# A change to a kernel

A Trainium2 kernel in raw Bass. Each change is traced through the code before it is run; then its result is given, and at the end why.

## The inputs

From the reference program:

~~~python
D_MODEL = 1024
BATCH = 1
SEQ = 256
DEPTH = 1
PLE_DIM = 256
BRANCH_WIDTH = D_MODEL // 2
N_BRANCH = 3
FOX_HEAD_DIM = 64
FOX_HEADS = BRANCH_WIDTH // FOX_HEAD_DIM
FOX_WIDTH = FOX_HEADS * FOX_HEAD_DIM
FOX_BLOCK = 128
SC_WIDTH = BRANCH_WIDTH
SC_KERNEL = 3
DN_HEAD_DIM = 128
DN_HEADS = BRANCH_WIDTH // DN_HEAD_DIM
DN_WIDTH = DN_HEADS * DN_HEAD_DIM
DN_CONV = 4
DN_CHUNK = 64
D_FF = 128 * ((8 * D_MODEL // 3 + 127) // 128)
FFN_CONV = 3
EPS = 1e-6
IN_SIZES = (3 * FOX_WIDTH, FOX_HEADS, 3 * SC_WIDTH, 3 * DN_WIDTH, DN_HEADS, DN_HEADS, DN_WIDTH, N_BRANCH * D_MODEL)
IN_WIDTH = sum(IN_SIZES)
DEPTH_2 = 2
CHUNK = 64
N_EVEN = (DEPTH_2 + 1) // 2
N_ODD = DEPTH_2 // 2
RMS_EPS = 1e-6
DIFF_HEADS = 4
DIFF_HEAD_DIM = 64
DIFF_V_DIM = 2 * DIFF_HEAD_DIM
DIFF_WIDTH = DIFF_HEADS * DIFF_V_DIM
Q_BLOCK = 128
POOL_WINDOWS = (2, 4, 8, 16)
POOL_GROUPS = len(POOL_WINDOWS)
POOL_WIDTH = D_MODEL // 2
POOL_GROUP_DIM = POOL_WIDTH // POOL_GROUPS
GLA_HEADS = 4
def setup_inputs(seed=0):
    out = dict(first_inputs(seed))
    for name, value in second_inputs(seed + 1).items():
        if name != "x":
            out[name + "_2"] = value
    return out
def setup_inputs(seed=0):
    import zlib
    import numpy as np
    out = dict(_drawn_inputs(seed))
    spreads = {}
    factors = {'fox_q_gain': 8.0,
     'fox_k_gain': 8.0,
     'dn_norm_gain': 6.541,
     'g_ffn': 3.455,
     'g_ple': 200.0,
     'norm_ffn_2': 2.971,
     'norm_final_2': 22.958,
     'ab_lambda_2': 5.118,
     'ab_subln_2': 31.518,
     'gla_b_gk_2': 3.81,
     'gla_norm_2': 200.0,
     'pool_scale_2': 6.47}
    for name, (base, spread) in spreads.items():
        noise = np.random.default_rng([zlib.crc32(name.encode()), seed]).standard_normal(out[name].shape)
        drawn = base * np.exp(spread * noise) if base else spread * noise
        out[name] = jnp.asarray(drawn.astype(out[name].dtype))
    for name, factor in factors.items():
        out[name] = (out[name] * factor).astype(out[name].dtype)
    return out
~~~

## The kernel

This version passes the check below. Parts that the changes do not touch are left out, as marked.

~~~python
import math
from contextlib import ExitStack
import concourse.bass as bass
from concourse import mybir
P = 128
ALU = mybir.AluOpType
ACT = mybir.ActivationFunctionType
AX = mybir.AxisListType
F32 = mybir.dt.float32
F32R = mybir.dt.float32r
UNIT = 2048
RAW = 3
# ... lines 13 to 17 left out
def build(nc, a):
    T, D = a["x"].shape[1:]
    TT = T // P
    KD = D // P
    FH, FD = a["b_fox_f"].shape[1], a["fox_q_gain"].shape[1]
# ... lines 23 to 32 left out
    NCH = T // CH
# ... lines 34 to 47 left out
    NSM = FH + 2 * DH
# ... lines 49 to 52 left out
    def add(kind, src, act, needs, groups, **more):
        free = [(g, taken[g]) for g in groups if more.get("first", True)]
        units.append(dict(kind=kind, src=src, act=act, needs=needs, free=free, **more))
# ... lines 56 to 60 left out
        before = [u for u in units if u["kind"] in "CB"]
        bank = 5 if before and before[-1]["kind"] == "C" and before[-1]["bank"] == 4 else 4
# ... lines 63 to 65 left out
    def units_t(w, c0, act, g, needs):
        return [add("T", rows_by_tile(w, 512 * h, 512, c0, 512), act, needs, [f"g{g}"], bank=2 * g,
# ... lines 68 to 76 left out
    def product(u, *then):
        order.append(("mm", u, 0))
        flush()
        order.append(("mm", u, 1))
# ... lines 81 to 85 left out
    def weave(fill, mixed):
        pending = []
        halves_ = [(u, part, then) for u, *then in fill for part in range(2)]
        scale, credit, done = len(halves_) / sum(n for n, _ in mixed), 0.0, 0
        def put(u, part, then):
            order.append(("mm", u, part))
# ... lines 92 to 109 left out
        for n, s in mixed:
# ... lines 111 to 137 left out
    step("norm", 0, [("x_in0", 16), ("x_in1", 16)])
    h_ready = [("norm_lo", KD)]
    for j in range(3):
        us = units_t(w_in, o_fox + 512 * j, "h", j % 2, h_ready)
        product(us[0])
        product(us[1], ("fox_qkv", j, us[-1], after(f"g{j % 2}")))
        if j == 0:
            step("load_params")
    flush()
    step("params")
    fill = []
    convs = {}
    for e in range(3 * DW // 256):
        u = unit_c(w_in, o_dn + 256 * e, "h", h_ready)
        convs["dn", e] = len(convs)
        fill.append((u, ("dn", e, convs["dn", e], u)))
    for e in range(BT // 2):
        for part in (1, 2, 0):
            u = unit_c(w_in, o_sc + part * SW + 256 * e, "h", h_ready)
# ... lines 157 to 163 stand in the diff
    def branch(n, g, need):
        bank, groups = (4, ["c4", "c5"]) if n < NB - 1 else (2 * g, [f"g{g}"])
        u = unit_b(a["w_branch"][0][n], 512 * g, "a", BT * n, [(need, 2)], bank, groups)
        return (u, ("merge", n, g, 0, u), ("merge", n, g, 1, u))
    fill = []
    for e in range(DW // 256):
        u = unit_c(w_in, o_z + 256 * e, "h", h_ready)
        fill.append((u, ("z", e, u)))
    products = {1: (0, 0), 3: (0, 1), 5: (1, 0), 8: (1, 1)}
    for e in range(NB * D // 256):
        if e == 8:
            early = len(fill)
        u = unit_c(w_in, o_gate + 256 * e, "h", h_ready)
        fill.append((u, ("gate", e, u)))
        if e in products:
            fill.append(branch(*products[e], ("fox_lo", "sc_lo")[products[e][0]]))
    mixed = [(0, ("dn_square",)), (0, ("dn_cum",)), (2, ("dn_unit",)), (1, ("dn_scale",))]
    for t in range(TT):
        mixed += [(4 if t == 0 else 1, ("dn_tok", t)), (1, ("dn_decay", t)), (1, ("dn_kk", t)), (2, ("dn_x0", t))]
    for l in range(1, 6):
        mixed += [(0.5, ("dn_y", 0, l)), (0, ("dn_y", 1, l)), (0.5, ("dn_z", 0, l)), (0, ("dn_z", 1, l))]
    mixed += [(1, ("dn_sol", 0)), (0, ("dn_sol", 1))]
    weave(fill[:early], mixed)
    mixed = []
    for c in range(NCH):
        mixed += [(1, ("dn_new", c)), (1, ("dn_state", c))]
        if c % 2:
            mixed += [(0, ("dn_sum", c // 2))]
    mixed += [(0, ("dn_out", 0)), (3, ("dn_out", 1))]
    weave(fill[early:], mixed)
# ... lines 194 to 207 left out
    step("norm", 1, [after("g0"), after("g1")])
    downs = {}
    NF = UPT // 2
    for c in range(NF + 1):
        if c < NF:
            for part in range(2):
                u = unit_c(a["w_up"][0], DFF * part + 256 * c, "h", [("norm_lo", 2 * KD)])
# ... lines 215 to 231 left out
    step("norm", 2, [after("g0"), after("g1")])
    u = out_product(a["w_ple_gate"][0], "h", [("norm_lo", 3 * KD)])
# ... lines 234 to 236 left out
    step("norm", 3, [("ple_added", t + 1) for t in range(TT)])
    h_ready = [("norm_lo", 4 * KD)]
# ... lines 239 to 248 left out
    mixed = list(attention(1))
    flush()
    weave(fill[:2], mixed[:7])
    weave(fill[2:], mixed[7:])
# ... lines 253 to 264 left out
    def squared_relu_part(i, norm):
        step("norm", norm, [after("g0"), after("g1")])
        n, rows_of = DFF2 // 256, {}
        for c in range(n + 1):
            if c < n:
                u = unit_c(a["ffn_w1_2"][i], 256 * c, "h", [("norm_lo", (norm + 1) * KD)])
# ... lines 271 to 286 left out
    step("norm", 5, [after("g0"), after("g1")])
    h_ready = [("norm_lo", 6 * KD)]
# ... lines 289 to 301 left out
    mixed = [(1, ("gla_pairs", 0))]
    for l in range(6):
        mixed += [(0, ("gla_arg", l)), (1, ("gla_mask", l)), (0, ("gla_mul", l)), (1, ("gla_pairs", l + 1))]
    mixed += [(0, ("gla_decay",)), (0.5, ("gla_mask", 6)), (0, ("gla_k",)), (1, ("gla_ktok",))]
    weave(fill, mixed)
# ... lines 307 to 316 left out
    step("mm", us[0], 0)
    step("mm", us[0], 1)
# ... lines 319 to 326 left out
    for s, nxt in ((i, order[i:]) for i, s in enumerate(order) if s[0] == "norm"):
        fresh[next(n[1] for n in nxt if n[0] == "mm")] = order[s][1]
# ... lines 329 to 331 left out
    with ctx:
# ... lines 333 to 335 left out
        def sem(name):
            if name not in sems:
                sems[name] = ctx.enter_context(nc.semaphore(name))
            return sems[name]
# ... lines 340 to 342 left out
        hhi = sb("hhi", [P, KD, T], F32R)
        hlo = sb("hlo", [P, KD, T], F32R)
        ahi = sb("ahi", [P, 3 * BT, T], F32R)
        alo = sb("alo", [P, 3 * BT, T], F32R)
        xs = sb("xs", [P, TT, D])
        x = sb("xres", [P, TT, D])
        ps = ctx.enter_context(nc.psum_tensor("ps", [P, 8, 512], F32))
        ident = sb("ident", [P, P])
# ... lines 351 to 359 left out
        bias16 = sb("bias16", [P, NSM])
        alog = sb("alog", [P, DH])
        SMALL = KD * (NSM + GR)
# ... lines 363 to 365 left out
        zz = sb("zz", [P, 4, TT, NSM])
        eps = sb("eps", [P, 1])
        warm = sb("warm", [P, 1])
        gcol0 = sb("gcol0", [P, KD])
        beta = sb("beta", [P, TT, DH])
        gg = sb("gg", [P, TT, DH])
        gx = sb("gx", [P, TT, 2, DH])
        gcol = sb("gcol", [P, TT, DH])
        gt = sb("gt", [P, TT, DH, 2])
        nmax = sb("nmax", [P, 2, 4])
        rsum = sb("rsum", [P, 2, 4])
        lamw = sb("lamw", [P, 8])
        conv = sb("conv", [P, 2, 2, PAD + T])
        cy = sb("cy", [P, 2, 2, T])
        diag = cy[:, 0, 0, :].rearrange("p (t n) -> p t n", t=TT)
        ARENA = nc.sbuf_bytes_remaining // 4 - 16
        arena = sb("arena", [P, ARENA])
        def view(base, n):
            assert base + n <= ARENA, (base, n, ARENA)
            return arena[:, base:base + n]
        def tiles(ap):
            return ap.rearrange("p (c t) -> p c t", t=T)
        def by(ap, n):
# ... lines 389 to 394 stand in the diff
        dnT = tiles(view(0, 3072))
        kcT = dnT[:, 2 * DH:3 * DH, :]
        gates = tiles(view(3072, 6144))
        fqkv = view(3072, 3072).rearrange("p (t n) -> p t n", t=TT)
        fT = tiles(view(6144, 2048))
        S2 = view(8192, 1024).rearrange("p (b n) -> p b n", b=2)
        PT2 = view(9216, 1024).rearrange("p (b n) -> p b n", b=2)
        fcum = view(10240, 2048).rearrange("p (t h j) -> p t h j", t=TT, h=FH)
        fbias = xs[:, :, :].rearrange("p t n -> p (t n)").rearrange("p (h j) -> p h j", h=FH)
        dsq = view(10240, 2048)
        kdec, rhsk, vb, qkT = [view(9216 + 1024 * i, 1024).rearrange("p (t h d) -> p t h d", t=TT, h=DH)
                               for i in range(4)]
        late_gates = [view(7168 + 512 * i, 512) for i in range(4)]
        own_ = [view(13312 + 512 * i, 512) for i in range(4)]
        DT = by(own_[3], DH)
        flat = [cy[:, i, :, :].rearrange("p a t -> p (a t)") for i in range(2)]
        X, XT, LT, Bl, Y = [[by(one, DH), by(two, DH)] for one, two in
                            zip(own_[0:3] + flat, late_gates + [own_[3]])]
        zT = xs[:, 0, :].rearrange("p (c t) -> p c t", t=T)
        S = by(xs[:, 1, 0:512], DH)
        EG = [by(xs[:, 1, 512:1024], DH), S]
        mg = gates[:, 0:KD, :]
# ... lines 417 to 425 left out
        pu, p1, p2, p3, p4 = [view(6656 + 1088 * i, 4 * (W0 + T)).rearrange("p (g t) -> p g t", g=4)
# ... lines 427 to 448 left out
        gy = view(6144, 1024).rearrange("p (c t) -> p c t", c=KD)
# ... lines 450 to 457 left out
        param("g_ffn", as_rows(a["g_ffn"][0], "(k p) -> k p"), 0, KD)
        param("g_ple", as_rows(a["g_ple"][0], "(k p) -> k p"), 0, KD)
        param("norm_mix", as_rows(a["norm_mix_2"], "i (k p) -> (i k) p"), 0, 2 * KD)
        param("norm_ffn", as_rows(a["norm_ffn_2"], "i (k p) -> (i k) p"), 0, 2 * KD)
        param("gla_norm", as_rows(a["gla_norm_2"][0], "h (k p) -> (h k) p"), 0, KD)
# ... lines 463 to 478 left out
        gains = [None, ("g_ffn", 0), ("g_ple", 0), ("norm_mix", 0), ("norm_ffn", 0),
                 ("norm_mix", KD), ("norm_ffn", KD)]
# ... lines 481 to 488 left out
        att = [dict(q=fT[:, 0:4, :], k=fT[:, 4:8, :], S=S2, PT=PT2), dict(q=qkf[:, 0:4, :], k=qkf[:, 4:8, :], S=S2b, PT=PT2b)]
# ... lines 490 to 510 left out
        def _(pool):
# ... lines 512 to 516 left out
            then(pool.memset(ident[:, :], 0.0))
            then(pool.affine_select(out=ident[:, :], in_=ident[:, :], compare_op=ALU.not_equal, fill=1.0,
# ... lines 519 to 521 left out
            made["ident"] = n[0]
# ... lines 523 to 553 left out
            E_ = W0 + T
# ... lines 555 to 564 left out
            for g, w in enumerate(POOLS):
                pool.tensor_tensor(pfix[:, g, :], sums[g][:, g, W0:W0 + 16], inv[:, g, :], ALU.mult)
                chained(pool.tensor_scalar(pr[:, g, 16:T], sums[g][:, g, W0 + 16:E_], 1.0 / w, None, ALU.mult))
            pool.tensor_tensor(pr[:, :, 16:T], pr[:, :, 16:T], pu[:, :, W0 + 16:E_], ALU.subtract)
            pool.tensor_tensor(pr[:, :, 0:16], pfix, pu[:, :, W0:W0 + 16], ALU.subtract).then_inc(sem("pool_r"), 1)
        @block.scalar
        def _(act):
# ... lines 572 to 585 left out
            def split_high(u):
# ... lines 587 to 589 left out
                act.activation(whi[:, u % SPLIT, :], raw[:, u % RAW, :], ACT.Copy).then_inc(sem("hi_done"), 1)
            def load_params():
# ... lines 592 to 603 left out
                act.dma_start(bias16[:, FH + DH:NSM], a["dn_dt_bias"][0].partition_broadcast(P))\
# ... lines 605 to 608 left out
                act.dma_start(wsm[0][:, :, 0:FH], rows_by_tile(w_in, 0, D, o_f, FH)).then_inc(sem("params_in"), 16)
                act.dma_start(wsm[0][:, :, FH:NSM], rows_by_tile(w_in, 0, D, o_b, 2 * DH)).then_inc(sem("params_in"), 16)
            def norm(i, waits):
# ... lines 612 to 615 left out
                    act.activation(ss[:, t, 0:1], ss[:, t, 0:1], ACT.Sqrt, scale=1.0 / D, bias=eps[:, :])\
                       .then_inc(sem("root_out"), 1)
                if i == 0:
                    split_high(0)
                for k in range(KD):
                    act.wait_ge(sem("norm_turned"), KD // 2 * i + k // 2 + 1)
                    if i == 0 and k == 0:
                        act.wait_ge(sem("gcol0_done"), 1)
                    act.activation(hhi[:, k, :], ps[:, bank0[i] + k // 2, (k % 2) * T:(k % 2 + 1) * T], ACT.Copy,
                                   scale=gain(i, k)).then_inc(sem("norm_hi"), 1)
                if i == 0:
                    split_high(1)
                if i == 4:
                    act.dma_start(bgk, a["gla_b_gk_2"]).then_inc(sem("gla_par"), 16)
                    act.dma_start(wgu, a["gla_w_gk_up_2"][0]).then_inc(sem("gla_par"), 16)
            def params():
                act.wait_ge(sem("constants"), made["all"])
                act.wait_ge(sem("params_in"), 16 * n_par)
# ... lines 634 to 643 stand in the diff
            def fox_qkv(j, u, freed):
                act.wait_ge(sem("unit_done"), u + 1)
                g = j % 2
                for t in range(TT):
                    ins = act.activation(fqkv[:, t, 512 * j:512 * (j + 1)], ps[:, 2 * g + t, :], ACT.Copy)
                ins.then_inc(sem(f"g{g}"), 1)
            def sc(e, part, j, u):
                act.wait_ge(sem("unit_done"), u + 1)
                out = cy[:, e % 2, :, :]
                if part == 1:
                    act.activation(out, tiles(ps[:, units[u]["bank"], :]), ACT.Copy).then_inc(took(u)[0], 1)
                if part == 0:
                    act.wait_ge(*took(u))
                    act.activation(ahi[:, BT + 2 * e:BT + 2 * e + 2, :], out, ACT.Copy).then_inc(sem("sc_hi"), 1)
            def conv_copy(j, u):
                act.wait_ge(sem("unit_done"), u + 1)
                if j >= 2:
                    act.wait_ge(sem("conv_read"), j - 1)
                act.activation(conv[:, j % 2, :, PAD:PAD + T], tiles(ps[:, units[u]["bank"], :]), ACT.Copy)\
                   .then_inc(took(u)[0], 1)
            def dn(e, j, u):
                conv_copy(j, u)
            def fox_turn(t):
                for b in range(2):
                    act.wait_ge(sem("fox_turned"), 2 * t + b + 1)
                    act.activation(fT[:, 4 * b:4 * b + 4, t * P:(t + 1) * P], by(ps[:, 2 * t + b, :], 4), ACT.Copy,
                                   scale=col("fox_gain", b)).then_inc(sem("fox_T"), 1)
            def fox_cum(t):
                for b in range(2):
                    act.wait_ge(sem("fox_cummed"), 2 * t + b + 1)
                    act.activation(fbias[:, 4 * b:4 * b + 4, t * P:(t + 1) * P], by(ps[:, 2 * t + b, :], 4), ACT.Copy,
# ... lines 675 to 684 left out
            def att_turn(w, g):
# ... lines 686 to 689 left out
                act.activation(att[w]["PT"][:, g % 2, 0:k], ps[:, 6 + g % 2, 0:k], ACT.Copy)\
                   .then_inc(sem(f"att{w}_PT"), 1)
            def fox_out():
                act.wait_ge(sem("att0_used"), 6)
                for b in range(2):
                    act.activation(ahi[:, 2 * b:2 * b + 2, :], tiles(ps[:, b, :]), ACT.Copy)\
# ... lines 696 to 698 left out
                act.activation(zT[:, 2 * e:2 * e + 2, :], tiles(ps[:, units[u]["bank"], :]), ACT.Silu)\
# ... lines 700 to 702 left out
                act.activation(gates[:, 2 * e:2 * e + 2, :], tiles(ps[:, units[u]["bank"], :]), ACT.Sigmoid)\
# ... lines 704 to 712 left out
            def dn_x0(t):
                act.wait_ge(sem("dn_x0_turned"), t + 1)
                act.activation(X[t], by(ps[:, 6, :], DH), ACT.Copy).then_inc(sem("dn_X"), 1)
            def dn_y(t, l):
                act.wait_ge(sem("dn_BX"), 2 * (l - 1) + t + 1)
                act.activation(Y[t], by(ps[:, 7 - t, :], DH), ACT.Copy).then_inc(sem("dn_Y"), 1)
            def dn_sol(t):
                act.wait_ge(sem("dn_solved"), 2 * t + 2)
                act.activation(kcT[:, :, t * P:(t + 1) * P], by(ps[:, 7, :], DH), ACT.Copy)\
# ... lines 722 to 730 left out
            def dn_out(t):
                act.wait_ge(sem("dn_y2"), t + 1)
                act.activation(ahi[:, 2 * BT:3 * BT, t * P:(t + 1) * P], XT[0], ACT.Copy).then_inc(sem("dn_hi"), 1)
            def merge(n_, g, b, u):
                if n_ == NB - 1:
                    s = slice(4 * g + 2 * b, 4 * g + 2 * b + 2)
                    act.wait_ge(sem("merged"), 2 * g + b + 1)
                    act.activation(hhi[:, s, :], mg[:, s, :], ACT.Copy).then_inc(sem("merged_hi"), 1)
            def up(c, part, u):
                conv_copy(len(convs) + 2 * c + part, u)
            def glu(c, down):
# ... lines 742 to 747 left out
                act.activation(ahi[:, s:s + 2, :], cy[:, 1, :, :], ACT.Copy).then_inc(sem("glu_hi"), 1)
# ... lines 749 to 755 left out
            def ple_p():
                act.wait_ge(sem("p_turned"), 1)
                act.activation(ahi[:, 4:6, :], tiles(ps[:, 6, :]), ACT.Copy).then_inc(sem("ple_hi"), 1)
            def ab_qk(e, u):
                act.wait_ge(sem("unit_done"), u + 1)
                act.wait_ge(sem("ple_added"), TT)
                act.activation(qkf[:, 2 * e:2 * e + 2, :], tiles(ps[:, units[u]["bank"], :]), ACT.Copy,
# ... lines 763 to 766 left out
            def ab_v(u):
                act.wait_ge(sem("unit_done"), u + 1)
                for t in range(TT):
                    ins = act.activation(vtok[:, t, :], ps[:, t, :], ACT.Copy)
                ins.then_inc(sem("g0"), 1)
            def pool_u(e, u):
                act.wait_ge(sem("unit_done"), u + 1)
                act.wait_ge(sem("pool_zero"), 1)
                act.activation(pu[:, 2 * e:2 * e + 2, W0:W0 + T], tiles(ps[:, units[u]["bank"], :]), ACT.Copy)\
# ... lines 776 to 779 left out
            def pool_mm():
                act.wait_ge(sem("pool_y"), 1)
                act.activation(ahi[:, 4:8, :], pr, ACT.Copy).then_inc(sem("pool_hi"), 1)
# ... lines 783 to 785 left out
            def ab_turn(b):
                act.wait_ge(sem("ab_oturned"), b + 1)
                act.activation(ahi[:, 0:4, b * P:(b + 1) * P], by(ps[:, 6 + b, :], 4), ACT.Copy,
# ... lines 789 to 793 left out
                act.activation(cy[:, i % 2, :, :], tiles(ps[:, units[u]["bank"], :]), ACT.Relu)\
                   .then_inc(took(u)[0], 1)
            def relu2_split(i, c, down):
# ... lines 797 to 800 left out
                act.activation(ahi[:, s:s + 2, :], cy[:, i % 2, :, :], ACT.Copy).then_inc(sem("relu2_hi"), 1)
            def gla_low():
                act.wait_ge(sem("gla_lowed"), 1)
                act.activation(gkT[0:GR, :], ps[0:GR, 6, 0:T], ACT.Copy).then_inc(sem("gla_gkT"), 1)
# ... lines 805 to 809 left out
            def gla_qk(e, u):
                act.wait_ge(sem("unit_done"), u + 1)
                act.activation(gqT[:, 2 * e:2 * e + 2, :], tiles(ps[:, units[u]["bank"], :]), ACT.Copy,
                               scale=(GK // GH) ** -0.5 if e < GK // 256 else 1.0).then_inc(took(u)[0], 1)
            def gla_cum():
                for b in range(2):
                    act.wait_ge(sem("gla_cummed"), b + 1)
                    act.activation(bcum[:, 2 * b:2 * b + 2, :], tiles(ps[:, 6 + b, :]), ACT.Copy,
# ... lines 818 to 825 left out
            def gla_ktok():
                for b in range(2):
                    act.wait_ge(sem("gla_kturned"), b + 1)
                    act.activation(kdt[:, 4 * b:4 * b + 4, :], by(ps[:, 6 + b, :], 4), ACT.Copy)\
                       .then_inc(sem("gla_kdt"), 1)
            def gla_v(u):
                for t in range(TT):
                    act.wait_ge(sem("half_done") if t == 0 else sem("unit_done"), u + 1)
                    act.activation(vg[:, t, :].rearrange("p (b n) -> p b n", b=2), ps[:, 2 * t:2 * t + 2, :],
                                   ACT.Copy).then_inc(sem(f"g{t}"), 1)
            def gla_g(e, u):
                act.wait_ge(sem("unit_done"), u + 1)
                act.activation(sgT[:, 2 * e:2 * e + 2, :], tiles(ps[:, units[u]["bank"], :]), ACT.Silu)\
# ... lines 839 to 843 left out
            def gla_turn(t):
                for b in range(2):
                    act.wait_ge(sem("gla_y"), 2 * t + b + 1)
                    act.activation(ahi[:, 4 * b:4 * b + 4, t * P:(t + 1) * P], gy[:, 4 * b:4 * b + 4, :],
                                   ACT.Copy).then_inc(sem("gla_hi"), 1)
# ... lines 849 to 852 left out
                    act.wait_ge(sem(waits[t][0]), waits[t][1])
                    square_sums([(xs[:, t, :], x[:, t, :], ss[:, t, 0:1])])
                    act.activation(ss[:, t, 0:1], ss[:, t, 0:1], ACT.Sqrt, scale=1.0 / D, bias=eps[:, :])\
                       .then_inc(sem("root_out"), 1)
            def fox_norm():
                for g, v in fox_taken:
                    act.wait_ge(sem(g), v)
                act.activation(xs[:, :, 0:2 * FW], fqkv[:, :, 0:2 * FW], ACT.Square).then_inc(sem("fox_sq"), 1)
                root(ss[:, :, :], 1.0 / FD)
            def dn_silu():
                act.wait_ge(sem("conv_read"), 3 * DW // 256)
                for i in range(3):
                    part = dnT[:, DH * i:DH * (i + 1), :]
                    act.activation(part, part, ACT.Silu).then_inc(sem("dn_silu"), 1)
                for i in range(2):
                    act.wait_ge(sem("dn_silu"), i + 1)
                    act.activation(tiles(dsq[:, 1024 * i:1024 * (i + 1)]), dnT[:, DH * i:DH * (i + 1), :], ACT.Square)\
                       .then_inc(sem("dn_sq"), 1)
            def dn_unit():
# ... lines 872 to 878 stand in the diff
                         dn_sol=dn_sol, dn_out=dn_out, merge=merge, up=up, ple_gate=ple_gate, ple_p=ple_p,
                         ab_qk=ab_qk, ab_v=ab_v, pool_u=pool_u, lam=lam, pool_mm=pool_mm,
                         relu2=relu2, gla_low=gla_low, gla_gate=gla_gate, gla_qk=gla_qk, gla_cum=gla_cum,
                         gla_arg=gla_arg, gla_decay=gla_decay, gla_ktok=gla_ktok, gla_v=gla_v,
                         gla_g=gla_g, gla_sum=gla_sum, gla_turn=gla_turn, final=final, fox_norm=fox_norm,
                         dn_silu=dn_silu, dn_unit=dn_unit, dn_sum=dn_sum, ab_sum=ab_sum, ab_turn=ab_turn)
            parts["mm"] = lambda u, part: split_high(u + LEAD) if part == 0 and u + LEAD < NU else None
            act.dma_start(grow[:, :], a["g_mix"][0].rearrange("(k p) -> k p", p=P)).then_inc(sem("gmix_in"), 16)
            act.wait_ge(sem("constants"), made["ident"])
            for s in order:
                if s[0] in parts:
                    parts[s[0]](*s[1:])
        @block.vector
        def _(dve):
            n = [0]
            def link(ins):
                n[0] += 1
                ins.then_inc(sem("dve_own"), 1)
                dve.wait_ge(sem("dve_own"), n[0])
# ... lines 898 to 913 left out
            def norm(i, waits):
                for t in range(TT):
                    root(ss[:, t, 0:1])
                    dve.tensor_scalar(diag[:, t, :], ident[:, :], ss[:, t, 0:1], None, ALU.mult)\
                       .then_inc(sem("norm_diag"), 1)
                if i == 0:
                    dve.wait_ge(sem("gmix_turned"), 1)
                    dve.tensor_copy(gcol0[:, :], ps[:, 0, 0:KD]).then_inc(sem("gcol0_done"), 1)
                    dve.wait_ge(sem("gcol0_done"), 1)
                    split_low(0)
                for k in range(KD):
                    dve.wait_ge(sem("norm_hi"), KD * i + (k | 1) + 1)
                    dve.scalar_tensor_tensor(out=hlo[:, k, :], in0=ps[:, bank0[i] + k // 2, (k % 2) * T:(k % 2 + 1) * T],
                                             scalar=gain(i, k), in1=hhi[:, k, :].bitcast(F32),
                                             op0=ALU.mult, op1=ALU.subtract).then_inc(sem("norm_lo"), 1)
                if i == 0:
                    split_low(1)
            def params():
                dve.wait_ge(sem("constants"), made["all"])
                dve.wait_ge(sem("small_hi"), 1)
                dve.tensor_tensor(smlo[:, :], smraw, smhi[:, :].bitcast(F32), ALU.subtract).then_inc(sem("small_lo"), 1)
                dve.wait_ge(sem("colp_turned"), 1)
                own(dve.tensor_copy(colp[:, :, :].rearrange("p b n -> p (b n)"), ps[:, 7, 0:3 * P]), "colp_done", 1)
# ... lines 937 to 951 stand in the diff
                link(dve.reciprocal(zz[:, 3], zz[:, 3]))
                link(dve.tensor_tensor(zz[:, 1], zz[:, 1], zz[:, 3], ALU.mult))
                link(dve.tensor_tensor(zz[:, 2], zz[:, 2], zz[:, 1], ALU.subtract))
                link(dve.scalar_tensor_tensor(out=gg[:, :, :], in0=zz[:, 0, :, FH + DH:NSM], scalar=0.0,
                                              in1=zz[:, 2, :, FH + DH:NSM], op0=ALU.max, op1=ALU.add))
                link(dve.scalar_tensor_tensor(out=gg[:, :, :], in0=gg[:, :, :], scalar=-1.0,
                                              in1=wide(alog[:, :].unsqueeze(1), [TT, DH]),
                                              op0=ALU.mult, op1=ALU.mult))
                own(dve.scalar_tensor_tensor(out=zz[:, 3], in0=zz[:, 0], scalar=0.0, in1=zz[:, 2],
                                             op0=ALU.min, op1=ALU.subtract), "small_lsg", 1)
                for t in range(TT):
                    dve.tensor_tensor(fcum[:, t], wide(tri[:, :].unsqueeze(1), [FH, P]),
                                      wide(zz[:, 3, t, 0:FH].unsqueeze(2), [FH, P]), ALU.mult)\
                       .then_inc(sem("fox_f"), 1)
            def sc(e, part, j, u):
                out = cy[:, e % 2, :, :]
                if part == 2:
                    dve.wait_ge(sem("unit_done"), u + 1)
                    dve.wait_ge(*took(u - 1))
                    own(dve.tensor_tensor(conv[:, j % 2, :, PAD:PAD + T], tiles(ps[:, units[u]["bank"], :]), out,
# ... lines 972 to 975 left out
                    own(dve.tensor_tensor(out, tiles(ps[:, units[u]["bank"], :]), out, ALU.mult), *took_name(u))
# ... lines 977 to 983 left out
            def taps(name, width, per_tap, tile0, j, out):
                for i in range(width - 1, -1, -1):
                    lag = width - 1 - i
                    for q in range(2):
                        src = conv[:, j % 2, q, PAD - lag:PAD - lag + T]
# ... lines 989 to 997 left out
            def taps_ffn(tile0, j, out):
                for i in range(2, -1, -1):
                    for q in range(2):
                        src = conv[:, j % 2, q, PAD - 2 + i:PAD - 2 + i + T]
# ... lines 1002 to 1010 left out
            def dn(e, j, u):
                dve.wait_ge(*took(u))
                taps("dn_conv", 4, 3 * BT, 2 * e, j, dnT[:, 2 * e:2 * e + 2, :])
            def fox_norm():
# ... lines 1015 to 1072 left out
            def dn_unit():
                root(ss[:, 0, :])
                for i in range(2):
                    dve.tensor_tensor(by(dsq[:, 1024 * i:1024 * (i + 1)], 8), wide(ident[:, :].unsqueeze(1), [8, P]),
                                      wide(ss[:, 0, 8 * i:8 * i + 8].unsqueeze(2), [8, P]), ALU.mult)\
                       .then_inc(sem("dn_dd"), 1)
            def dn_scale():
                q, k = dnT[:, 0:DH, :], dnT[:, DH:2 * DH, :]
                for i, (part, s) in enumerate(((q, DV ** -0.5), (k, 1.0))):
                    dve.wait_ge(sem("dn_bc"), 2 * i + 2)
                    two = ps[:, 2 * i:2 * i + 2, :].rearrange("p b (c t) -> p (b c) t", t=T)
# ... lines 1084 to 1103 left out
            def dn_decay(t):
                dve.tensor_tensor(X[t], wide(tri64[:, :].unsqueeze(1), [DH, P]),
                                  wide(gg[:, t, :].unsqueeze(2), [DH, P]), ALU.mult).then_inc(sem("dn_gb"), 1)
                dve.tensor_tensor(XT[t], wide(ident[:, :].unsqueeze(1), [DH, P]),
# ... lines 1108 to 1122 left out
            def dn_x0(t):
                link(dve.tensor_tensor(Bl[t], LT[t], wide(lev[:, 0, :].unsqueeze(1), [DH, P]), ALU.mult))
                dve.tensor_tensor(XT[t], wide(ident[:, :].unsqueeze(1), [DH, P]), Bl[t], ALU.subtract)\
# ... lines 1126 to 1175 left out
            def merge(n_, g, b, u):
# ... lines 1177 to 1180 left out
                gate_ = gates[:, KD * n_ + s:KD * n_ + s + 2, :]
                ins = dve.tensor_tensor(gate_, tiles(ps[:, units[u]["bank"] + b, :]), gate_, ALU.mult)
# ... lines 1183 to 1195 left out
            def merge_lo(i):
                dve.wait_ge(sem("merged_hi"), i + 1)
                s = slice(2 * i, 2 * i + 2)
                dve.tensor_tensor(hlo[:, s, :], mg[:, s, :], hhi[:, s, :].bitcast(F32), ALU.subtract)\
# ... lines 1200 to 1270 left out
            def gla_mask(l):
                dve.wait_ge(sem("gla_paired"), 2 * l + 2)
                two = ps[:, 6:8, :].rearrange("p b (g i) -> p (b g) i", i=P)
                mask = ident[:, :] if l == 0 else lev[:, l - 1, :]
# ... lines 1275 to 1280 left out
            def gla_arg(l):
# ... lines 1282 to 1287 left out
                m = GH * T // (2 * s)
# ... lines 1289 to 1326 left out
                        dve.wait_ge(*ready)
                for b in range(2):
                    dve.wait_ge(sem("gla_oturned"), 2 * t + b + 1)
                    for i in range(4 * b, 4 * b + 4):
                        ins = dve.scalar_tensor_tensor(out=gy[:, i, :], in0=by(ps[:, 6 - 2 * t + b, :], 4)[:, i % 4, :],
                                                       scalar=col("gla_norm", i),
                                                       in1=sgT[:, i, t * P:(t + 1) * P],
                                                       op0=ALU.mult, op1=ALU.mult)
                    own(ins, "gla_y", 2 * t + b + 1)
                for b in range(2):
                    dve.wait_ge(sem("gla_hi"), 2 * t + b + 1)
                    s = (slice(None), slice(4 * b, 4 * b + 4), slice(t * P, (t + 1) * P))
                    own(dve.tensor_tensor(alo[s], gy[:, 4 * b:4 * b + 4, :], ahi[s].bitcast(F32), ALU.subtract),
                        "gla_lo", 2 * t + b + 1)
            def final(waits):
                dve.wait_ge(sem("nfin_in"), 16)
                for t in range(TT):
                    root(ss[:, t, 0:1])
                    dve.scalar_tensor_tensor(out=xs[:, t, :], in0=x[:, t, :], scalar=ss[:, t, 0:1], in1=nfin,
# ... lines 1346 to 1352 stand in the diff
                         dn_decay=dn_decay, dn_kk=dn_kk, dn_x0=dn_x0, dn_y=dn_y, dn_z=dn_z, dn_sol=dn_sol,
                         dn_new=dn_new, dn_state=dn_state, dn_out=dn_out, merge=merge, merge_lo=merge_lo, resid=resid, up=up,
                         ple_p=ple_p, ple_x=ple_x, ab_qk=ab_qk, lam=lam, pool_mm=pool_mm,
                         relu2=relu2, gla_gate=gla_gate, gla_mask=gla_mask, gla_mul=gla_mul,
                         gla_k=gla_k, gla_arg=gla_arg, gla_decay=gla_decay, gla_chunk=gla_chunk,
                         final=final)
            parts["mm"] = lambda u, part: split_low(u + LEAD) if part == 1 and u + LEAD < NU else None
            dve.wait_ge(sem("constants"), made["ident"])
            for s in order:
                if s[0] in parts:
                    parts[s[0]](*s[1:])
        @block.tensor
        def _(pe):
            def mm(u, part):
                w = units[u]
                s = u % SPLIT
                if part == 0:
                    pe.wait_ge(sem("lo_done"), u + 1)
                    if u not in fresh:
# ... lines 1372 to 1377 left out
                free = w["free"] if w["kind"] == "T" else w["free"][part:part + 1]
# ... lines 1379 to 1381 left out
                hi, lo = (hhi, hlo) if w["act"] == "h" else (ahi, alo)
                k0 = w.get("k0", 0)
                def normed(k):
                    if first and u in fresh:
                        pe.wait_ge(sem("norm_lo"), KD * fresh[u] + k + 1)
                if w["kind"] in "CB":
                    nk, width = (KD, 256) if w["kind"] == "C" else (4, 512)
                    n = width // P // 2
                    for ct in range(part * n, part * n + n):
                        out = ps[:, w["bank"] + ct // 2, (ct % 2) * T:(ct % 2 + 1) * T]
# ... lines 1392 to 1398 left out
                else:
                    nk, banks = (4, [(w.get("bank", 0) + part, 0)]) if w["kind"] == "T" else \
                        (2, [(2 * part + b, b) for b in range(2)])
                    width = 512 if w["kind"] == "T" else D
                    for bank, b in banks:
                        out = ps[:, bank, :]
                        for k in range(nk):
                            at = k * width + 512 * b
                            wh, wl = whi[:, s, at:at + 512], wlo[:, s, at:at + 512]
                            xh = hi[:, k0 + k, part * P:(part + 1) * P]
                            xl = lo[:, k0 + k, part * P:(part + 1) * P]
# ... lines 1410 to 1412 left out
                            pe.matmul(out, xh, wh, start=start, stop=False)
                            pe.matmul(out, xh, wl, start=False, stop=False)
                            ins = pe.matmul(out, xl, wh, start=False, stop=stop)
                ins.then_inc(sem("half_done") if part == 0 else sem("unit_done"), 1)
            def norm(i, waits):
                if i == 0:
                    pe.wait_ge(sem("gmix_in"), 16)
                    pe.transpose(ps[:, 0, 0:KD], grow[:, :], ident[0:KD, 0:KD]).then_inc(sem("gmix_turned"), 1)
                for t in range(TT):
                    pe.wait_ge(sem("norm_diag"), TT * i + t + 1)
                    for k in range(KD):
                        at = (k % 2) * T + t * P
                        ins = pe.matmul(ps[:, bank0[i] + k // 2, at:at + P], x[:, t, k * P:(k + 1) * P], diag[:, t, :],
                                        start=True, stop=True)
                        if t == TT - 1 and k % 2:
                            ins.then_inc(sem("norm_turned"), 1)
            def params():
                pe.wait_ge(sem("params_in"), 16 * n_par)
                for b in range(3):
                    ins = pe.transpose(ps[:, 7, b * P:(b + 1) * P], rows[:, b, :], ident[:, :])
                ins.then_inc(sem("colp_turned"), 1)
# ... lines 1434 to 1446 stand in the diff
                for b in range(2):
                    for c in range(4):
                        at = FW * b + c * P
                        ins = pe.transpose(ps[:, 2 * t + b, c * P:(c + 1) * P], fqkv[:, t, at:at + P], ident[:, :])
                    ins.then_inc(sem("fox_turned"), 1)
            def fox_cum(t):
                pe.wait_ge(sem("fox_f"), TT)
                pe.wait_ge(sem("fox_T"), 4)
                for b in range(2):
                    out = by(ps[:, 2 * t + b, :], 4)
                    if t:
                        lf = zz[:, 3, 0, 4 * b:4 * b + 4].unsqueeze(2).to_broadcast([P, 4, P])
                        pe.matmul(out, ones[:, :], lf, start=True, stop=False)
                    pe.matmul(out, ones[:, :], fcum[:, t, 4 * b:4 * b + 4, :], start=t == 0, stop=True)\
                      .then_inc(sem("fox_cummed"), 1)
            def att_scores(w, g):
                b, maps = groups[g]
                width = P * (b + 1)
# ... lines 1465 to 1480 left out
            def att_turn(w, g):
                pe.wait_ge(sem(f"att{w}_p"), g + 1)
                for i, (at, _, _) in enumerate(turned(w, g)):
                    ins = pe.transpose(ps[:, 6 + g % 2, i * P:(i + 1) * P], att[w]["S"][:, g % 2, at:at + P],
                                       ident[:, :])
                ins.then_inc(sem(f"att{w}_turned"), 1)
            def att_values(w, g):
# ... lines 1488 to 1494 left out
                for i, (_, f, kt) in enumerate(turned(w, g)):
                    pT = att[w]["PT"][:, g % 2, i * P:(i + 1) * P]
                    if w == 0:
                        at = (f // 2 % 2) * T + b * P
# ... lines 1499 to 1523 left out
            def dn_tok(t):
                pe.wait_ge(sem("dn_qk"), 2)
                for j, c0 in enumerate((DH, 2 * DH)):
                    for h in range(DH):
                        ins = pe.transpose(ps[:, 2 * t + j, h * P:(h + 1) * P], dnT[:, c0 + h, t * P:(t + 1) * P],
                                           ident[:, :])
# ... lines 1530 to 1547 left out
            def dn_x0(t):
                pe.wait_ge(sem("dn_x0"), t + 1)
                pe.wait_ge(sem("dn_edt"), t + 1)
                for h in range(DH):
                    ins = pe.transpose(ps[:, 6, h * P:(h + 1) * P], XT[t][:, h, :], ident[:, :])
# ... lines 1553 to 1608 left out
            def dn_out(t):
# ... lines 1610 to 1613 left out
                for h in range(DH):
                    ins = pe.transpose(ps[:, 6, h * P:(h + 1) * P], rhsk[:, t, h, :], ident[:, :])
                ins.then_inc(sem("dn_oturned"), 1)
            def ple_p():
                pe.wait_ge(sem("p_in"), 16)
                for k in range(2):
                    for t in range(TT):
                        at = k * T + t * P
                        ins = pe.transpose(ps[:, 6, at:at + P], ptok[:, t, k * P:(k + 1) * P], ident[:, :])
                ins.then_inc(sem("p_turned"), 1)
            def pool_mm():
                pe.wait_ge(sem("pool_r"), 1)
                pe.wait_ge(sem("pw_in"), 32)
                for g in range(4):
                    ins = pe.matmul(ps[:, 4 + g // 2, (g % 2) * T:(g % 2 + 1) * T], pw[:, g, :], pr[:, g, :],
                                    start=True, stop=True)
                ins.then_inc(sem("pool_mmed"), 1)
            def ab_turn(b):
                pe.wait_ge(sem("ab_onorm"), b + 1)
                pe.wait_ge(sem("att1_PT"), 6)
                for h in range(4):
                    ins = pe.transpose(ps[:, 6 + b, h * P:(h + 1) * P], ob[:, b, h, :], ident[:, :])
                ins.then_inc(sem("ab_oturned"), 1)
            def gla_low():
                pe.wait_ge(sem("norm_lo"), 6 * KD)
                out = ps[0:GR, 6, 0:T]
                for k in range(KD):
                    pe.matmul(out, wlow[1][:, k, :], hhi[:, k, :], start=k == 0, stop=False)
                    pe.matmul(out, wlow[1][:, k, :], hlo[:, k, :], start=False, stop=False)
                    ins = pe.matmul(out, wlow[2][:, k, :], hhi[:, k, :], start=False, stop=k == KD - 1)
# ... lines 1644 to 1651 left out
            def gla_cum():
                pe.wait_ge(sem("gla_la"), 1)
                for b in range(2):
                    for h in (2 * b, 2 * b + 1):
                        for t in range(TT):
                            at = (h % 2) * T + t * P
# ... lines 1658 to 1675 left out
            def gla_ktok():
                pe.wait_ge(sem("gla_C"), 7)
                pe.wait_ge(sem("gla_took"), 7)
                for t in range(TT):
                    for h in range(GH):
                        ins = pe.transpose(ps[:, 6 + t, h * P:(h + 1) * P], Cl[:, h, t * P:(t + 1) * P], ident[:, :])
# ... lines 1682 to 1702 left out
                                            vg[own_, t, h * GV:(h + 1) * GV], start=True, stop=True)
                        ins.then_inc(sem("gla_supd"), 1)
            def gla_turn(t):
                pe.wait_ge(sem("gla_onorm"), t + 1)
                if t:
                    for ready in gla_g_ready:
                        pe.wait_ge(*ready)
                else:
                    pe.wait_ge(sem("gla_S"), NCH - 1)
                for b in range(2):
                    for i in range(4):
                        at = (4 * b + i) * P
                        h, d0 = at // GV, at % GV
                        ins = pe.transpose(ps[:, 6 - 2 * t + b, i * P:(i + 1) * P], og[t][:, h, d0:d0 + P], ident[:, :])
                    ins.then_inc(sem("gla_oturned"), 1)
            gla_g_ready = [took(s[2]) for s in order if s[0] == "gla_g"][-2:]
            ab_qk_ready = [took(s[2]) for s in order if s[0] == "ab_qk"][2:]
            ab_v_ready = [took(s[1] - 1) for s in order if s[0] == "ab_v"][0]
# ... lines 1721 to 1727 stand in the diff
                         dn_out=dn_out, dn_unit=dn_unit, ple_p=ple_p, pool_mm=pool_mm, ab_turn=ab_turn, gla_low=gla_low,
                         gla_gate=gla_gate, gla_cum=gla_cum, gla_pairs=gla_pairs, gla_ktok=gla_ktok,
                         gla_chunk=gla_chunk, gla_turn=gla_turn)
            pe.wait_ge(sem("constants"), made["ident"])
            for s in order:
                if s[0] == "params":
                    pe.wait_ge(sem("constants"), made["all"])
                if s[0] in parts:
                    parts[s[0]](*s[1:])
_INS = ["x", "p", "g_mix", "w_in", "b_fox_f", "fox_q_gain", "fox_k_gain", "sc_conv_w", "dn_conv_w", "dn_a_log",
        "dn_dt_bias", "dn_norm_gain", "w_branch", "w_o", "g_ffn", "w_up", "ffn_conv_w", "w_down", "g_ple",
        "w_ple_gate", "w_ple", "norm_mix_2", "norm_ffn_2", "norm_final_2", "ab_w_in_2", "ab_lambda_2",
        "ab_subln_2", "pool_w_2", "pool_scale_2", "ab_w_out_2", "gla_w_in_2", "gla_w_gk_up_2", "gla_b_gk_2",
        "gla_norm_2", "gla_w_out_2", "ffn_w1_2", "ffn_w2_2"]
def kernel(**inputs):
    import numpy as _np
    import concourse.bacc as _bacc
    from concourse import mybir as _mybir
# ... lines 1746 to 1757 left out
~~~

## The check

Each version is built for the chip and then run in the instruction-level simulator with its race detector on. The run must end, and the outputs must be finite and agree with the reference within bounds. A version can fail by a data race, a semaphore race, a deadlock, NaN or inf, wrong values, a read of memory that it has not written, or a refusal by the build. The simulator fills memory that was never written with NaN and refuses most reads of bytes that still belong to an earlier tile.

## Change 1, to the kernel above

~~~diff
--- before.py
+++ after.py
@@ -157,7 +157,7 @@
             if part == 1:
                 convs["sc", e] = len(convs)
             fill.append((u, ("sc", e, part, convs["sc", e], u)))
-    mixed = [(0, ("small",)), (1, ("fox_norm",)), (3, ("fox_turn", 0)), (0, ("fox_turn", 1)), (1, ("fox_cum", 0)),
+    mixed = [(0, ("small",)), (0, ("small_turn",)), (1, ("fox_norm",)), (3, ("fox_turn", 0)), (0, ("fox_turn", 1)), (1, ("fox_cum", 0)),
              (0, ("fox_cum", 1))]
     mixed += list(attention(0)) + [(0, ("dn_silu",)), (1, ("fox_out",))]
     weave(fill, mixed)
@@ -389,6 +389,7 @@
             return ap.rearrange("p (h i) -> p h i", h=n)
         rows = view(0, 3 * P).rearrange("p (b n) -> p b n", b=3)
         grow = view(3 * P, P)[0:KD, :]
+        smT = view(12288, T)[0:NSM, :]
         smraw = view(4 * P, SMALL)
         wsm, wlow = [[m[:, at:at + KD * n].rearrange("p (k n) -> p k n", k=KD) for m in (smraw, smhi[:, :], smlo[:, :])]
                      for at, n in ((0, NSM), (KD * NSM, GR))]
@@ -634,10 +635,13 @@
                 act.activation(smhi[:, :], smraw, ACT.Copy).then_inc(sem("small_hi"), 1)
                 act.wait_ge(sem("colp_done"), 3)
             def small():
+                act.wait_ge(sem("small_done"), 1)
+                act.activation(smT, ps[0:NSM, 6, 0:T], ACT.Copy).then_inc(sem("small_exp"), 1)
+            def small_turn():
                 act.wait_ge(sem("small_abs"), 1)
                 act.activation(zz[:, 1], zz[:, 1], ACT.Exp, scale=-1.0).then_inc(sem("small_exp"), 1)
                 act.activation(alog[:, :], alog[:, :], ACT.Exp).then_inc(sem("small_exp"), 1)
-                act.wait_ge(sem("small_exp"), 2)
+                act.wait_ge(sem("small_exp"), 3)
                 act.activation(zz[:, 2], zz[:, 1], ACT.Ln, bias=1.0).then_inc(sem("small_exp"), 1)
                 act.wait_ge(sem("small_lsg"), 1)
                 act.activation(beta[:, :, :], zz[:, 3, :, FH:FH + DH], ACT.Exp).then_inc(sem("small_exp"), 1)
@@ -872,7 +876,7 @@
                 act.wait_ge(sem("dn_ss"), 1)
                 act.activation(ss[:, 0, :], ps[:, 0, 0:16], ACT.Sqrt, bias=eps[:, :]).then_inc(sem("root_out"), 1)
             fox_taken = [s[3] for s in order if s[0] == "fox_qkv"]
-            parts = dict(norm=norm, params=params, small=small, fox_qkv=fox_qkv, sc=sc, dn=dn, fox_turn=fox_turn,
+            parts = dict(norm=norm, params=params, small=small, small_turn=small_turn, fox_qkv=fox_qkv, sc=sc, dn=dn, fox_turn=fox_turn,
                          load_params=load_params, glu=glu, relu2_split=relu2_split, ple_load=ple_load,
                          fox_cum=fox_cum, att_scores=att_scores, att_turn=att_turn, fox_out=fox_out, z=z,
                          gate=gate, dn_cum=dn_cum, dn_decay=dn_decay, dn_x0=dn_x0, dn_y=dn_y,
@@ -937,15 +941,15 @@
                 own(dve.tensor_scalar(col("fox_gain", 0), col("fox_gain", 0), FD ** -0.5, None, ALU.mult),
                     "colp_done", 2)
                 own(dve.tensor_scalar(col("subln", 0), col("subln", 0), 1.0 - LI, None, ALU.mult), "colp_done", 3)
-            def small():
+            def small_turn():
                 dve.wait_ge(sem("params_in"), 16 * n_par)
                 link(dve.memset(bias16[:, FH:FH + DH], 0.0))
-                dve.wait_ge(sem("small_done"), 1)
+                dve.wait_ge(sem("small_done"), 2)
                 link(dve.tensor_tensor(zz[:, 0], ps[:, 6, 0:TT * NSM].rearrange("p (t n) -> p t n", t=TT),
                                        wide(bias16[:, :].unsqueeze(1), [TT, NSM]), ALU.add))
                 dve.scalar_tensor_tensor(out=zz[:, 1], in0=zz[:, 0], scalar=-1.0, in1=zz[:, 0], op0=ALU.mult,
                                          op1=ALU.max).then_inc(sem("small_abs"), 1)
-                dve.wait_ge(sem("small_exp"), 3)
+                dve.wait_ge(sem("small_exp"), 4)
                 link(dve.tensor_scalar(zz[:, 3], zz[:, 1], 1.0, None, ALU.add))
                 link(dve.scalar_tensor_tensor(out=zz[:, 1], in0=zz[:, 3], scalar=-1.0, in1=zz[:, 1],
                                               op0=ALU.add, op1=ALU.subtract))
@@ -1346,7 +1350,7 @@
                                              op0=ALU.mult, op1=ALU.mult).then_inc(sem("final_x"), 1)
             gla_g_ready = [took(s[2]) for s in order if s[0] == "gla_g"][-2:]
             gla_qk_ready = [took(s[2]) for s in order if s[0] == "gla_qk"][2:]
-            parts = dict(norm=norm, params=params, small=small, sc=sc, dn=dn, fox_norm=fox_norm, dn_scale=dn_scale,
+            parts = dict(norm=norm, params=params, small_turn=small_turn, sc=sc, dn=dn, fox_norm=fox_norm, dn_scale=dn_scale,
                          dn_sum=dn_sum, ab_sum=ab_sum, ab_turn=ab_turn, gla_sum=gla_sum, gla_turn=gla_turn,
                          att_scores=att_scores, att_norm=att_norm, glu=glu, relu2_split=relu2_split,
                          fox_out=fox_out, dn_unit=dn_unit, dn_cum=dn_cum, dn_tok=dn_tok,
@@ -1434,13 +1438,16 @@
             def small():
                 pe.wait_ge(sem("norm_lo"), KD)
                 pe.wait_ge(sem("small_lo"), 1)
+                out = ps[0:NSM, 6, 0:T]
+                for k in range(KD):
+                    pe.matmul(out, wsm[1][:, k, :], hhi[:, k, :], start=k == 0, stop=False)
+                    pe.matmul(out, wsm[1][:, k, :], hlo[:, k, :], start=False, stop=False)
+                    ins = pe.matmul(out, wsm[2][:, k, :], hhi[:, k, :], start=False, stop=k == KD - 1)
+                ins.then_inc(sem("small_done"), 1)
+            def small_turn():
+                pe.wait_ge(sem("small_exp"), 1)
                 for t in range(TT):
-                    out = ps[:, 6, t * NSM:(t + 1) * NSM]
-                    for k in range(KD):
-                        xh, xl = hhi[:, k, t * P:(t + 1) * P], hlo[:, k, t * P:(t + 1) * P]
-                        pe.matmul(out, xh, wsm[1][:, k, :], start=k == 0, stop=False)
-                        pe.matmul(out, xh, wsm[2][:, k, :], start=False, stop=False)
-                        ins = pe.matmul(out, xl, wsm[1][:, k, :], start=False, stop=k == KD - 1)
+                    ins = pe.transpose(ps[:, 6, t * NSM:(t + 1) * NSM], smT[:, t * P:(t + 1) * P], ident[0:NSM, 0:NSM])
                 ins.then_inc(sem("small_done"), 1)
             def fox_turn(t):
                 pe.wait_ge(sem("fox_qk"), t + 1)
@@ -1721,7 +1728,7 @@
             gla_qk_ready = [took(s[2]) for s in order if s[0] == "gla_qk"][2:]
             v0 = [s[1] for s in order if s[0] == "gla_v"][0] - 3
             gla_v_ready = [(sem(g), v + 1) for g, v in units[v0]["free"]]
-            parts = dict(mm=mm, norm=norm, params=params, small=small, fox_turn=fox_turn, fox_cum=fox_cum,
+            parts = dict(mm=mm, norm=norm, params=params, small=small, small_turn=small_turn, fox_turn=fox_turn, fox_cum=fox_cum,
                          att_scores=att_scores, att_turn=att_turn, att_values=att_values,
                          dn_square=dn_square, dn_cum=dn_cum, dn_tok=dn_tok, dn_decay=dn_decay, dn_kk=dn_kk,
                          dn_x0=dn_x0, dn_y=dn_y, dn_z=dn_z, dn_sol=dn_sol, dn_new=dn_new, dn_state=dn_state,
~~~

### Trace

1. Hunks in order.
 - Schedule: `("small_turn",)` with weight 0 follows `("small",)`.
 - Arena: new `smT = view(12288, T)[0:NSM, :]`.
 - ACT `small`: waits `small_done` 1, copies PSUM bank 6 to `smT`, increments `small_exp`.
 - ACT `small_turn`: takes the old body; its own wait on `small_exp` goes 2 to 3.
 - ACT parts: gains `small_turn`.
 - DVE: `small` becomes `small_turn`; `small_done` 1 to 2, `small_exp` 3 to 4.
 - DVE parts: `small` is replaced.
 - PE `small`: output is now `ps[0:NSM, 6, 0:T]` with operands swapped. PE `small_turn`: two transposes back into bank 6.
 - PE parts: gains `small_turn`.

2. Schedule. The weights enter `scale = len(halves_) / sum(n for n, _ in mixed)`; adding 0 leaves that sum alone. Other steps such as `("fox_turn", 1)` already have weight 0. ACT, DVE and PE each walk `order` and run `if s[0] in parts`. PE and ACT have both names and DVE has only `small_turn`. No printed engine keeps an old `small` that would run twice.

3. Shapes. FH = 512/64 = 8 and DH = 512/128 = 4, so NSM = 8 + 8 = 16; T = 256, KD = 8, TT = 2. In PE `small`, the stationary operand `wsm[1][:, k, :]` is [128, 16], the moving operand `hhi[:, k, :]` is [128, 256], and the output is [16, 256]. That is 1024 bytes of a 2 KiB bank. `gla_low` has the same form, `pe.matmul(out, wlow[1][:, k, :], hhi[:, k, :], ...)` into `ps[0:GR, 6, 0:T]`, with operands from the same `smhi` and `smlo` tensors. SBUF in, PSUM out: legal.

4. Are the values the same? Before: xh·wh, xh·wl, xl·wh for each k. Now: wh·xh, wh·xl, wl·xh. The same three products, with the result laid out as [n, token]. k = 0 opens with `start=k == 0`; k = 3 adds three products with no start; k = 7 closes with `stop=k == KD - 1`. Only one group is open in bank 6, so the zero-region clearing that the Trainium skill describes for PSUM cannot cut another group there. All 256 columns of partitions 0-15 are written before the copy.

5. Transposes. For t = 0 the input is `smT[:, 0:128]`, [16, 128], the identity is [16, 16], and the output is `ps[:, 6, 0:16]`, [128, 16]. For t = 1 the input is columns 128:256 and the output columns 16:32. DVE reads `ps[:, 6, 0:TT * NSM]`, columns 0:32, as (t n). That matches the old layout exactly: token on partitions, then t, then n. `grow` is transposed in the same manner with `ident[0:KD, 0:KD]`. All operands are fp32, and `ident` is waited for at the top of PE.

6. Could the transpose overwrite bank 6 while ACT reads it? The copy carries `.then_inc(sem("small_exp"), 1)` and PE waits `small_exp` 1. The other increments of `small_exp` stand in ACT `small_turn` behind `act.wait_ge(sem("small_abs"), 1)`. That needs DVE, which needs `small_done` 2, which needs these transposes. So the first unit can come only from the copy. The same increment also covers `smT` being written before PE reads it.

7. Could DVE touch bank 6 too early? `small_done` reaches 1 after the last matmul and 2 after the last transpose. Matmuls complete in program order by the Trainium skill's TensorE page, so the increment on the second transpose covers both. DVE waits for 2, and ACT has already finished its read. No two engines are in the bank together.

8. Counts of `small_exp`. Copy 1, Exp of `zz[:, 1]` 2, Exp of `alog` 3, Ln 4, beta 5. ACT's wait before Ln is 3: both Exps are in. DVE's wait is 4: Ln has landed. Both shifts by one are right.

9. Does another wait on `small_exp` remain at the old total 4, meant for beta? The printed code shows none, and the readers of `beta` are in left-out lines. If such a wait existed, it would now be met by Ln rather than beta. Later ACT work that DVE waits on, such as `fox_norm`'s root before `root_out`, sits after beta on ACT's queue, which is strict FIFO by the skill's PSUM page. The printed `fox_qkv` also increments only on its last activation. This stays a residual risk, not a finding.

10. Is there a cycle? PE `small` waits for `norm_lo` 8 and `small_lo` 1, the latter from DVE `params`, an earlier step. ACT waits for PE `small`; PE `small_turn` waits for the ACT copy; DVE waits for PE; ACT `small_turn` waits for `small_abs`; DVE waits for Ln; ACT's beta waits for `small_lsg`. Each engine runs these in the same order and every wait points to something earlier in that chain. It terminates.

11. Whose bytes are at 12288? `fcum` and `dsq` cover 10240 to 12288, ending just below. `qkT` is `9216 + 1024 * 3` = 12288 to 13312, so `smT` (12288 to 12544) lies inside it. `own_` starts at 13312. Of the printed early residents, `rows` and `grow` end at 512, `smraw` starts there in the `dnT` range, `fqkv` is 3072 to 6144, `fT` ends at 8192, and `PT2` ends at 10240. None overlaps. The arena already needs 13312 + 2048 = 15360 words, so the assert holds.

12. Could `qkT` be written before PE has read `smT`? Its name belongs to the delta-net phase, woven after `attention(0)` and `fox_out`. PE `fox_cum` waits `fox_f`, which DVE raises only after `small_done` 2, so later dn work lies behind the transposes. The writer's line is left out.

13. Reuse of bank 6 afterwards. `att_turn` writes `ps[:, 6 + g % 2]` and follows `fox_cum`, whose wait `fox_f` TT comes from DVE after the linked add that reads bank 6. Before `small`, PE waits `norm_lo` KD, as it did.

14. Removed lines: DVE `small` keeps every wait under the new name, including `params_in`. PE keeps both waits in `small`. No ordering goes away.

15. Weighing. The riskiest new access is the transpose into bank 6 over the data that ACT is copying out; `pe.wait_ge(sem("small_exp"), 1)` closes it. The remaining doubt is an unseen wait on `small_exp` or an unseen early user of 12288. The forecast is that the version passes.

Verdict before the run: it passes the check (chance of passing: 86 in 100).

### Result

The version passed the check.

## Why change 1 passed

A near version failed with a data race:

~~~text
PsumBankConflict: PSUM bank conflict (core 0): PE WRITE(ps) and the earlier DVE READ(ps) both use PSUM bank 7, partitions 0-31, and nothing orders them: the earlier instruction is DVE instruction #23 and engine PE is only synchronized with DVE instructions through #22.
Prior Instruction I-2030 : DVE TensorCopy wait:S[colp_turned]>=1 out=[dt.float32@colp_set:[[384, 128], [1, 384]]] in=[dt.float32@ps_set+3584:[[4096, 128], [1, 384]]]  update:S[colp_done]++1
[cut]
~~~

From that version to this one:

~~~diff
--- before.py
+++ after.py
@@ -637,5 +637,5 @@
             def small():
                 act.wait_ge(sem("small_done"), 1)
-                act.activation(smT, ps[0:NSM, 7, 0:T], ACT.Copy).then_inc(sem("small_exp"), 1)
+                act.activation(smT, ps[0:NSM, 6, 0:T], ACT.Copy).then_inc(sem("small_exp"), 1)
             def small_turn():
                 act.wait_ge(sem("small_abs"), 1)
@@ -1439,5 +1439,5 @@
                 pe.wait_ge(sem("norm_lo"), KD)
                 pe.wait_ge(sem("small_lo"), 1)
-                out = ps[0:NSM, 7, 0:T]
+                out = ps[0:NSM, 6, 0:T]
                 for k in range(KD):
                     pe.matmul(out, wsm[1][:, k, :], hhi[:, k, :], start=k == 0, stop=False)
~~~

The easiest break was the choice of PSUM bank for the new [16, 256] product. In the passing version `small` writes `ps[0:NSM, 6, 0:T]`. ACT copies it to `smT` and increments `small_exp`, PE waits `small_exp` 1 before transposing into the same bank, and DVE reads only after `small_done` 2. Those lines order the transposes behind ACT's copy, and DVE's read behind the transposes.

The near version differs only in using bank 7 for the product and for ACT's copy. Bank 7 had an earlier reader: in `params`, DVE runs `own(dve.tensor_copy(colp..., ps[:, 7, 0:3 * P]), "colp_done", 1)`. The message names that TensorCopy, I-2030, against a PE write in bank 7, partitions 0-31; the write is likely the first matmul of `small`. PE's printed waits there are `norm_lo` KD and `small_lo` 1. DVE issues the `small_lo` subtraction just before the copy, so that wait does not cover it: the message puts PE at DVE instruction #22 and the copy at #23. ACT waits `colp_done` 3, but the printed PE `small` does not.

The deciding rule, two engines on one bank and quadrant must be ordered, is stated by the Trainium skill's PSUM page and by the message.

The trace in hindsight. Steps 6 and 7 hold: the order of copy, transpose and DVE read in bank 6.

Step 13 is thin on accesses before the change's own: it says "Before `small`, PE waits `norm_lo` KD, as it did", leaving out `small_lo` there, and never asks who last read the chosen bank. That was the question on which the near version failed.



Steps 9, 11 and 12 leave readers of `beta`, other early users of word 12288 and the writer of `qkT` to left-out lines. The pass settles for the simulator that none of these breaks the run; it settles nothing about the chip.

To carry over. When a product is moved to or widened in a PSUM bank, find the last access to that bank by each other engine and check that the writer is ordered after that very instruction, not only after one issued just before it on the same queue.
